# A change to a kernel

A Trainium2 kernel in raw Bass. Each change is traced through the code before it is run; then its result is given, and at the end why.

## The inputs

From the reference program:

~~~python
D_MODEL = 1024
BATCH = 1
SEQ = 256
DEPTH = 1
N_MEM = 256
HEAD_DIM = 64
FOX_HEADS = D_MODEL // HEAD_DIM
FOX_W = FOX_HEADS * HEAD_DIM
SB_HEADS = D_MODEL // HEAD_DIM
SB_W = SB_HEADS * HEAD_DIM
LRU_W = D_MODEL
LRU_BLOCKS = D_MODEL // HEAD_DIM
LRU_BW = LRU_W // LRU_BLOCKS
LRU_CONV = 4
LRU_C = 8.0
MEM_HEADS = 4
MEM_HD = D_MODEL // MEM_HEADS
MEM_W = MEM_HEADS * MEM_HD
N_BRANCH = 4
BRANCH_W = D_MODEL
D_FF = ((8 * D_MODEL // 3 + 255) // 256) * 256
FFN_CONV = 3
Q_BLOCK = 128
EPS = 1e-6
N_IN = 3 * FOX_W + FOX_HEADS + 2 * LRU_W + 3 * SB_W + MEM_W + N_BRANCH * D_MODEL
DEPTH_2 = 2
GRID_W = 64
CTX_LEN = 256
BRANCH_W_2 = 512
NA_HEADS = 8
NA_DH = BRANCH_W_2 // NA_HEADS
NA_WIN_R = 8
NA_WIN_C = 16
DA_HEADS = 4
DA_DH = 64
DA_VD = 2 * DA_DH
DA_QK = DA_HEADS * 2 * DA_DH
GM_GROUPS = 4
GM_CHUNK = 128
GM_GW = BRANCH_W_2 // GM_GROUPS
N_BRANCH_2 = 3
N_EXPERTS = 16
EC_CAPACITY = 2
EXPERT_FF = 1024
ROPE_THETA = 10000.0
ROPE_AXIS = DA_DH // 2
N_MOD = 6
def setup_inputs(seed=0):
    out = dict(first_inputs(seed))
    for name, value in second_inputs(seed + 1).items():
        if name != "x":
            out[name + "_2"] = value
    return out
def setup_inputs(seed=0):
    import zlib
    import numpy as np
    out = dict(_drawn_inputs(seed))
    spreads = {}
    factors = {'attn_norm_g': 5.416,
     'mem_norm_g': 8.0,
     'fox_q_norm_g': 8.0,
     'fox_k_norm_g': 8.0,
     'lru_conv_b': 4.619,
     'lru_b_a': 21.411,
     'lru_b_x': 8.0,
     'mem_q_norm_g': 8.0,
     'mem_k_norm_g': 8.0,
     'b_gate': 8.0,
     'ffn_norm_g': 4.198,
     'ffn_conv_b': 8.0,
     'g_norm1_2': 3.32,
     'g_norm2_2': 4.277,
     'na_rpb_2': 25.742,
     'da_lam_q1_2': 7.172,
     'da_lam_k1_2': 8.0,
     'da_lam_q2_2': 5.335,
     'da_lam_k2_2': 43.196,
     'da_subln_g_2': 25.078,
     'gm_ln_g_2': 5.86,
     'gm_ln_b_2': 8.0,
     'gm_b_s_2': 3.535}
    for name, (base, spread) in spreads.items():
        noise = np.random.default_rng([zlib.crc32(name.encode()), seed]).standard_normal(out[name].shape)
        drawn = base * np.exp(spread * noise) if base else spread * noise
        out[name] = jnp.asarray(drawn.astype(out[name].dtype))
    for name, factor in factors.items():
        out[name] = (out[name] * factor).astype(out[name].dtype)
    return out
~~~

## The kernel

This version passes the check below. Parts that the changes do not touch are left out, as marked.

~~~python
from contextlib import ExitStack, contextmanager
import numpy as np
import concourse.bass as bass
from concourse import mybir
F32 = mybir.dt.float32
F32R = mybir.dt.float32r
ACT = mybir.ActivationFunctionType
ALU = mybir.AluOpType
AX = mybir.AxisListType
P = 128
D = 1024
DC = D // P
T = 256
# ... lines 14 to 16 left out
FF = 2816
FC = FF // P
LAYERS = 2
BW = 512
BC = BW // P
NA_HEADS = BW // HD
EXPERTS = 16
CAP = 2 * T // EXPERTS
MODC = 6 * DC
GRID = 64
# ... lines 27 to 29 left out
R = 4
PIECE = 1024
WORDS = 2 * PIECE
AHEAD = 3
# ... lines 34 to 41 stand in the diff
                  ("sb_add", 2 * T), ("sb_neg", 2 * T), ("cos", T), ("sin", T), ("before", 2 * T),
                  ("slots", CAP), ("head_sum", DC * 16), ("row_sum", 4 * 16)):
    CONSTS[_name] = (_at, _at + _n)
# ... lines 45 to 55 left out
PAR2 = {}
# ... lines 57 to 59 left out
    PAR2[_name] = (_at, _at + _n)
    _at += _n
N_PAR2 = _at
N_PAR = max(N_PAR1, N_PAR2)
TILE = DC * 512
STREAM_WORDS = (6 + 4 + 6 + 6 + 16 + 2 + FC // 2) * TILE + FC * D \
# ... lines 66 to 71 stand in the diff
        self.p = 0
        self.s = 0
        self.g = 0
        self.i = None
        self.pieces_per = 0
# ... lines 77 to 79 left out
    def base(self, kind):
        return self.rounds.get(kind, 0)
    def add(self, kind, n):
        self.rounds[kind] = self.base(kind) + n
# ... lines 84 to 89 stand in the diff
        v = self.g // NB + k
        return v if self.i is None else v + self.i * self.banks_per
def one(i):
    return slice(i, i + 1) if isinstance(i, int) else bass.ds(i, 1)
def span(i, n):
    return slice(i * n, i * n + n) if isinstance(i, int) else bass.ds(i * n, n)
def build(nc, a, out):
    ctx = ExitStack()
    with ctx:
        sb = lambda name, shape: ctx.enter_context(nc.sbuf_tensor(name, shape, F32))
        sem = lambda name: ctx.enter_context(nc.semaphore(name))
        with ExitStack() as place:
            ring = place.enter_context(nc.sbuf_tensor("ring", [P, R, WORDS], F32))
# ... lines 103 to 106 left out
        A = ctx.enter_context(nc.sbuf_tensor("A", [P, 2, DC, 2 * T], F32R))
        AH, AL = A[:, 0], A[:, 1]
# ... lines 109 to 112 left out
        par = sb("par", [P, N_PAR])
        MOD = sb("MOD", [P, MODC, 2])
        gmod = sb("gmod", [P, DC, 2])
        small = sb("small", [P, 64])
        rowst = sb("rowst", [16, 2 * T])
        ps = ctx.enter_context(nc.psum_tensor("ps", [P, 8, 512], F32))
        def cst(name):
            lo, hi = CONSTS[name]
            return const[:, lo:hi]
        def p1(name, c=0, n=1):
            lo = PAR1[name][0] + c
            return par[:, lo:lo + n]
        def p2(name, c=0, n=1):
            lo = PAR2[name][0] + c
            return par[:, lo:lo + n]
        ident = cst("ident")
        ones = cst("ones")
        def wk(at, *shape):
            n = int(np.prod(shape))
            v = WK[:, at:at + n]
            if len(shape) == 1:
                return v
            names = "abcd"[:len(shape)]
            return v.rearrange(f"p ({' '.join(names)}) -> p {' '.join(names)}",
                               **{x: s for x, s in zip(names[1:], shape[1:])})
        def f32(x):
            return x.bitcast(F32)
        landed = [sem(f"landed{s}") for s in range(R)]
        hi_done = [sem(f"hi_done{j}") for j in range(4)]
        lo_done = [sem(f"lo_done{j}") for j in range(4)]
        piece_used = [sem(f"piece_used{j}") for j in range(4)]
        bank_full = [sem(f"bank_full{b}") for b in range(NB)]
        bank_free = [sem(f"bank_free{b}") for b in range(NB)]
# ... lines 146 to 152 left out
        pool_step = sem("pool_step")
# ... lines 154 to 168 left out
        sb_incl = sem("sb_incl")
        sb_logw = sem("sb_logw")
        sb_w = sem("sb_w")
        norm_sq = sem("norm_sq")
        norm_sd = sem("norm_sd")
        norm_r = sem("norm_r")
        x_hi = sem("x_hi")
# ... lines 176 to 188 stand in the diff
        lru_xc = sem("lru_xc")
        lru_ri = sem("lru_ri")
# ... lines 191 to 199 left out
        silu_c = sem("silu_c")
        split_c = sem("split_c")
# ... lines 202 to 206 left out
        aff_exp = sem("aff_exp")
        affinities = sem("affinities")
# ... lines 209 to 221 stand in the diff
            def __call__(self, ins):
                ins.then_inc(self.sem, 1)
                self.n += 1
                self.eng.wait_ge(self.sem, self.n if self.i is None else self.n + self.i * self.per)
        @contextmanager
        def loop(eng, cur, n, pieces=0, banks=0, steps=None, steps_per=0):
            assert pieces % (2 * R) == 0 and banks % NB == 0
            p0, g0, ahead = cur.p, cur.g, cur.s - cur.p
# ... lines 230 to 247 left out
        def split_hi(act, cur):
            j, slot, at = cur.s % 4, cur.s // 2 % R, cur.s % 2 * PIECE
            act.wait_ge(landed[slot], cur.piece_use(cur.s, 1, 16, 2 * R))
            if cur.s >= 4:
                act.wait_ge(piece_used[j], cur.piece_use(cur.s))
            nc.scalar.activation(piece_hi[:, j, :], ring[:, slot, at:at + PIECE], ACT.Copy).then_inc(hi_done[j], 1)
# ... lines 254 to 273 stand in the diff
            nc.tensor.matmul(out_, l[0], r[0], start=first, stop=False)
            nc.tensor.matmul(out_, l[0], r[1], start=False, stop=False)
            return nc.tensor.matmul(out_, l[1], r[0], start=False, stop=last)
        def bank_parts(pe, cur, parts, turn=False):
            b = cur.bank()
            if cur.g >= NB:
                pe.wait_ge(bank_free[b], cur.bank_use())
            for rows, at, n, pairs in parts:
                for k, (l, r) in enumerate(pairs):
                    if turn:
                        last = nc.tensor.transpose(ps[0:rows, b, at:at + n], l, r)
                    else:
                        last = nc.tensor.matmul(ps[0:rows, b, at:at + n], l, r,
                                                start=(k == 0), stop=(k == len(pairs) - 1))
            last.then_inc(bank_full[b], 1)
            cur.g += 1
        def read_bank(eng, cur, mine, op, piece=False):
            b = cur.bank()
            if mine:
                eng.wait_ge(bank_full[b], cur.bank_use(1))
                if piece:
                    eng.sem_inc(piece_used[cur.p % 4], 1)
                op(ps[:, b, :]).then_inc(bank_free[b], 1)
            cur.g += 1
            if piece:
                next_piece(eng, cur)
        def skip_fm(eng, cur, banks, kc=DC):
            for j in range(banks):
                read_bank(eng, cur, False, None, piece=(kc == DC or j % 2 == 1))
        def fm_banks(pe, cur, moving, n, banks, kc=DC, ready=None):
            for c in range(banks):
                b = cur.bank()
                if cur.g >= NB:
                    pe.wait_ge(bank_free[b], cur.bank_use())
                for k in range(kc):
                    block = c * kc + k
                    if block % 8 == 0:
                        hi, lo = piece_of(pe, cur)
# ... lines 312 to 314 left out
                    last = three(ps[:, b, 0:n], (hi[:, at], lo[:, at]), moving(k), k == 0, k == kc - 1)
# ... lines 316 to 338 left out
        def copies(eng, who, cur, dst, banks, n, scale=1.0, func=None, tm=False):
# ... lines 340 to 342 left out
                def op(bank, j=j):
                    if who == "act":
                        return nc.scalar.activation(dst(j), bank[:, 0:n], func or ACT.Copy, scale=scale)
                    return nc.vector.tensor_scalar(dst(j), bank[:, 0:n], scale, None, ALU.mult)
# ... lines 347 to 357 left out
        SQ = wk(0, DC, 2 * T)
# ... lines 359 to 361 left out
        def skip_banks(cur, n):
            cur.g += n
# ... lines 364 to 417 left out
            def product(r):
                pe.wait_ge(att_saved, CREDIT + base + r)
                for a, rows, col, pairs in at["pv"](r):
                    if a < len(chunks):
                        pe.wait_ge(att_copied, CREDIT + cbase + r * len(chunks) + a + 1)
                    for j, (l, m) in enumerate(pairs):
                        last = nc.tensor.matmul(ps[rows, 6 + col // 512, col % 512:col % 512 + T], l, m,
                                                start=(j == 0), stop=(j == len(pairs) - 1))
                last.then_inc(att_y, 1)
# ... lines 427 to 467 left out
            def save(r):
                act.wait_ge(att_y, CREDIT + base + r + 1)
                dst, src = at["save"](r)
                nc.scalar.activation(dst, src, ACT.Copy).then_inc(att_saved, 1)
# ... lines 472 to 534 left out
            def save(r):
                return y[:, r, y0:y0 + T], ps[:, 6, 0:T]
            return dict(n=n, nk=nk, diff=diff, bias=bias, qk=qk, pv=pv, save=save)
        YT = wk(6400 + 6144, 4, DC, T)
        QT, KT, VT = wk(6400, DC, T), wk(6400 + 2048, DC, T), wk(6400 + 4096, TT, D)
# ... lines 540 to 554 left out
                def op(bank, c=c):
                    dst = XT[:, c, col0:col0 + n]
                    if who == "act":
                        return nc.scalar.activation(dst, bank[:, 0:n], ACT.Copy)
                    return nc.vector.tensor_copy(dst, bank[:, 0:n])
                read_bank(eng, cur, (who == "act") == (c % 2 == 0), op)
        def main_norm_pe(pe, cur, n, split=True):
# ... lines 562 to 571 left out
        def main_norm_act(act, cur, steps, n, shift=None, split=True):
# ... lines 573 to 593 left out
        def main_norm_dve(dve, cur, steps, n, gain, shift=None, split=True):
# ... lines 595 to 631 left out
        def head_norm_pe(pe, cur, h, between=lambda: None):
# ... lines 633 to 647 left out
        def head_norm_act(act, cur, steps, h, after_squares=lambda: None, between=lambda: None):
# ... lines 649 to 657 left out
        def qk_written(eng, cur, behind=0):
            for g in (cur.g - behind - 2, cur.g - behind - 1):
                eng.wait_ge(bank_free[g % NB], g // NB + 1)
        def head_norm_dve(dve, cur, steps, h, between=lambda: None):
# ... lines 662 to 672 left out
                def op(bank, c=c):
                    for x, _, cols, gain, _ in h["parts"]:
                        ins = nc.vector.scalar_tensor_tensor(x[:, c, :], x[:, c, :], gain(c), bank[:, cols],
                                                             ALU.mult, ALU.mult)
                    return ins
# ... lines 678 to 685 left out
        def qk_pe(pe, cur, kq=0, kk=0, ready=None):
            fm_banks(pe, cur, in_a(kq)(T), T, DC, ready=ready)
            fm_banks(pe, cur, in_a(kk)(T), T, DC)
        def v_pe(pe, cur, kv=0):
            for _ in range(2):
                tm_tile(pe, cur, kv, TT)
        def qk_read(eng, who, cur, q_scale=1.0):
# ... lines 693 to 745 left out
        def sb_pe(pe, cur):
# ... lines 747 to 754 left out
            def sums(r):
                L = SB_L[r % 2]
# ... lines 757 to 836 left out
                def op(bank, c=c):
                    nc.scalar.activation(LR[:, c, :], bank[:, 0:T], ACT.Sigmoid, bias=p1("b_a", c))
                    return nc.scalar.activation(LI[:, c, :], bank[:, T:2 * T], ACT.Sigmoid, bias=p1("b_x", c))
# ... lines 840 to 883 left out
        def merge_loop(eng, cur, branches, kc, one_branch, steps=None, per=0):
# ... lines 885 to 911 left out
                        def op(bank, j=j):
                            b = {} if bias is None else {"bias": bias(i, 4 * h + j)}
                            return nc.scalar.activation(GATE[:, j, 0:n], bank[:, 0:n], ACT.Sigmoid, **b)
# ... lines 915 to 930 left out
                        def op(bank, j=j):
                            steps(nc.vector.tensor_tensor(GATE[:, j, 0:n], GATE[:, j, 0:n], bank[:, 0:n], ALU.mult))
                            m = MIXT[:, 4 * h + j, 0:n]
                            return nc.vector.tensor_tensor(m, m, GATE[:, j, 0:n], ALU.add)
# ... lines 935 to 948 left out
        def out_dve(dve, cur, n, gain=None):
# ... lines 950 to 953 left out
                    def op(bank, c=c):
                        if gain is None:
                            return nc.vector.tensor_tensor(XT[:, c, 0:n], XT[:, c, 0:n], bank[:, 0:n], ALU.add)
                        for st in range(n // T):
                            tok = slice(st * T, (st + 1) * T)
                            ins = nc.vector.scalar_tensor_tensor(XT[:, c, tok], bank[:, tok], gain(c, st),
                                                                 XT[:, c, tok], ALU.mult, ALU.add)
                        return ins
# ... lines 962 to 969 left out
        def up_loop(eng, cur, tile_, steps=None, per=0):
# ... lines 971 to 984 left out
        def up_dve(dve, cur, steps):
# ... lines 986 to 988 left out
            def tile_(n):
                for j in range(2):
                    f = FH[:, one(2 * n + j), :].squeeze(1)
                    def op(bank, j=j):
                        return nc.vector.tensor_copy(FG_RAW[:, j, :], bank[:, 0:T])
                    read_bank(dve, cur, True, op, piece=True)
                for j in range(2):
# ... lines 996 to 1003 left out
                    nc.vector.scalar_tensor_tensor(f[:, 2:T], FG_RAW[:, j, 0:T - 2], par1("ffn_w", 2 * n + j),
                                                   f[:, 2:T], ALU.mult, ALU.add).then_inc(conv_done, 1)
                    g = cur.g + j
                    dve.wait_ge(bank_full[g % NB], cur.bank_use(1 + g // NB - cur.g // NB))
                    dve.sem_inc(piece_used[cur.p % 4], 1)
# ... lines 1009 to 1011 left out
                    def op(bank, f=f):
                        return nc.vector.tensor_tensor(f, f, bank[:, 0:T], ALU.mult)
# ... lines 1014 to 1035 left out
            down_read(act, cur, None)
        def down_dve(dve, cur):
            split_x_dve(dve, cur, [(FH[:, s, :], FHR[:, 0, s, :], FHR[:, 1, s, :]) for s in FGROUPS])
# ... lines 1039 to 1117 stand in the diff
            steps(nc.vector.tensor_scalar(gmod[:, :, :], MOD[:, which * DC:(which + 1) * DC, :], 1.0, None, ALU.add))
            steps(nc.vector.tensor_tensor(gmod[:, :, :], gmod[:, :, :], gb, ALU.mult))
        def proj2_pe(pe, cur, nq, ready=None, between=lambda: None):
# ... lines 1121 to 1124 left out
        def proj2_read(eng, who, cur, nq, between=lambda: None):
# ... lines 1126 to 1145 left out
                    def op(bank, c=c):
                        return nc.vector.tensor_tensor(ROT[:, c, :], bank[:, 0:T], cst("sin"), ALU.mult)
# ... lines 1148 to 1196 left out
        def gmlp_mix_pe(pe, cur, tt, layer):
# ... lines 1198 to 1201 left out
            for m in range(tt):
                g = cur.g - tt
                pe.wait_ge(bank_free[g % NB], g // NB + 1)
                bank_parts(pe, cur, [(P, c * P, P, [(GU[:, m, c * P:(c + 1) * P], ident)]) for c in range(BC)], turn=True)
        def gmlp_mix_dve(dve, cur, steps, tt):
            for m in range(tt):
                def op(bank, m=m):
                    for g in range(4):
                        u = GU[:, m, g * P:(g + 1) * P]
                        ins = nc.vector.scalar_tensor_tensor(u, bank[:, g * P:(g + 1) * P], p2("b_s", g), u,
                                                             ALU.add, ALU.mult)
                    return ins
                read_bank(dve, cur, True, op)
            skip_banks(cur, tt)
        def gmlp_mix_act(act, cur, tt):
            skip_banks(cur, tt)
# ... lines 1218 to 1224 stand in the diff
        PH = wk(18432, 4, EXPERTS * CAP)
# ... lines 1226 to 1235 stand in the diff
            tt = 2 * st
            wr = p2("w_router", 0, DC * 16).rearrange("p (k e) -> p k e", k=DC)
            bank_parts(pe, cur, [(P, m * 16, 16, [(HF[:, k, m * P:(m + 1) * P], wr[:, k, :]) for k in range(DC)])
# ... lines 1239 to 1243 left out
            pe.wait_ge(affinities, cur.base("route") + 1)
            bank_parts(pe, cur, [(16, m * P, P, [(AFF[:, m, :], ident)]) for m in range(tt)], turn=True)
            g = cur.g - 1
            pe.wait_ge(bank_free[g % NB], g // NB + 1)
            for e in range(EXPERTS):
                bank_parts(pe, cur, [(P, 0, st * T, [(sel[:, e, :], AFFT[:, 0:st * T])])])
            pe.wait_ge(onehot, 2 * cur.base("route") + 1)
# ... lines 1251 to 1256 left out
            pe.wait_ge(onehot, 2 * cur.base("route") + 2)
# ... lines 1258 to 1262 left out
        def route_act(act, cur, steps, st):
            tt = 2 * st
            act.wait_ge(aff_logits, cur.base("route") + 1)
# ... lines 1266 to 1272 left out
            for m in range(tt):
                if m == 0:
                    act.wait_ge(bank_free[(cur.g - 1) % NB], (cur.g - 1) // NB + 1)
                nc.scalar.activation(H2_HI[:, m, :], H2[:, m, :], ACT.Copy).then_inc(h2_hi, 1)
# ... lines 1277 to 1283 stand in the diff
                        GT[:, s, 2 * half:2 * half + 2, :], bank.rearrange("p (g t) -> p g t", g=2), ACT.Copy))
            cur.add("route", 1)
        def route_pool(pool, cur, st):
            for m in range(2 * st):
# ... lines 1288 to 1293 stand in the diff
            aux = AUX[:, 0:tt]
            wide = lambda x: x.unsqueeze(2).to_broadcast([P, tt, 16])
            g = cur.g
            dve.wait_ge(bank_full[g % NB], g // NB + 1)
# ... lines 1298 to 1301 left out
            dve.wait_ge(aff_exp, cur.base("route") + 1)
            steps(nc.vector.tensor_reduce(aux, aff, AX.X, ALU.add))
            steps(nc.vector.reciprocal(aux, aux))
            nc.vector.tensor_tensor(aff, aff, wide(aux), ALU.mult).then_inc(affinities, 1)
            dve.wait_ge(affinities, cur.base("route") + 1)
            skip_banks(cur, 2 * tt + 1)
            before = cst("before").rearrange("p (m t) -> p m t", m=2)
            for e in range(EXPERTS):
                if e >= 2:
                    dve.wait_ge(bank_free[(cur.g - 2) % NB], (cur.g - 2) // NB + 1)
                def op(bank, e=e):
                    for s in range(st):
                        for m in range(2):
                            row, av = bank[:, s * T:(s + 1) * T], AFF[:, 2 * s + m, e:e + 1]
# ... lines 1316 to 1324 left out
            dve.wait_ge(bank_free[(cur.g - 1) % NB], (cur.g - 1) // NB + 1)
# ... lines 1326 to 1328 left out
            ph = PH.rearrange("p m (e s) -> p m e s", e=EXPERTS)
            for m in range(tt):
                ins = nc.vector.tensor_tensor(one_hot[:, m], slots, RANKS[:, 0, m, :].unsqueeze(2).to_broadcast([P, EXPERTS, CAP]),
                                              ALU.is_equal)
# ... lines 1333 to 1339 stand in the diff
            for m in range(tt):
                ins = nc.vector.tensor_tensor(ph[:, m], f32(one_hot[:, m]), AFF[:, m, :].unsqueeze(2).to_broadcast([P, EXPERTS, CAP]),
                                              ALU.mult)
# ... lines 1343 to 1481 stand in the diff
                                     for s in range(st)])
        def scatter_dve(dve, cur, st):
            for c in range(DC):
                def op(bank, c=c):
                    for s in range(st):
                        tok = slice(s * T, (s + 1) * T)
                        ins = nc.vector.scalar_tensor_tensor(XT[:, c, tok], bank[:, tok], MOD[:, 5 * DC + c, s:s + 1],
                                                             XT[:, c, tok], ALU.mult, ALU.add)
                    return ins
# ... lines 1491 to 1509 left out
        def _(sp):
            def load(t, j):
                sp.dma_start(ring[:, j, :], a["stream"][one(t)].rearrange("a p w -> (a p) w")).then_inc(landed[j], 16)
# ... lines 1513 to 1518 left out
            with sp.Fori(0, N_SLOTS // R - 1) as i:
                for j in range(R):
                    q = 2 * j + 1
                    sp.wait_ge(piece_used[q % 4], i * 2 + (q // 4 + 1))
# ... lines 1523 to 1796 left out
        def _(pool):
# ... lines 1798 to 1822 left out
            pool.dma_start(par[:, 0:N_PAR2], a["par2"][0]).then_inc(loads, 16)
# ... lines 1824 to 1826 left out
            for layer in range(LAYERS):
# ... lines 1828 to 1846 left out
                barrier(pool, cur)
                barrier(pool, cur)
# ... lines 1849 to 1855 stand in the diff
                if layer < LAYERS - 1:
                    pool.dma_start(par[:, 0:N_PAR2], a["par2"][layer + 1]).then_inc(loads, 16)
# ... lines 1858 to 1864 left out
def _rows(w):
    return w.reshape(-1, P, w.shape[1]).transpose(1, 0, 2)
def _stream(x):
    parts = []
    def put(w):
        parts.append(w.reshape(P, -1))
    def tm(w, lo, hi):
        w = _rows(w)
        for c in range(lo, hi, 512):
            put(w[:, :, c:c + 512])
# ... lines 1875 to 1892 left out
    fm(x["w_out"][0], 0, D)
    for j in range(FC // 2):
        fm(x["w_up"][0], j * 256, (j + 1) * 256)
# ... lines 1896 to 1902 stand in the diff
        for n in range(3):
            for h in range(2):
                lo = 8 * BW + n * D + h * 512
                fm(w, lo, lo + 512)
# ... lines 1907 to 1917 stand in the diff
    for w in parts:
        while w.shape[1]:
# ... lines 1920 to 1923 left out
def _constants():
# ... lines 1925 to 1930 left out
    row = (i[:, None] + P * np.arange(2)[None, :])
# ... lines 1932 to 1938 left out
    place = np.where((f < 32)[:, None], (t // GRID)[None, :], (t % GRID)[None, :]).astype(np.float32)
# ... lines 1940 to 1956 left out
    for name, (lo, hi) in CONSTS.items():
# ... lines 1958 to 1961 left out
def _params(table, values, n):
    par = np.zeros((P, n), np.float32)
    for name, (lo, hi) in table.items():
# ... lines 1965 to 2022 left out
~~~

## The check

Each version is built for the chip and then run in the instruction-level simulator with its race detector on. The run must end, and the outputs must be finite and agree with the reference within bounds. A version can fail by a data race, a semaphore race, a deadlock, NaN or inf, wrong values, a read of memory that it has not written, or a refusal by the build. The simulator fills memory that was never written with NaN and refuses most reads of bytes that still belong to an earlier tile. The race detector takes semaphore waits and drains, with what follows from them, as order. Queue order serves between TensorE's matmuls and transposes, except in the row-tile case below; on another engine it does not order a compute instruction's write after an earlier compute instruction's read, whatever the distance. It also counts as data races, when nothing orders them, two engines on one PSUM bank and 32-partition quadrant, reads included; two matmuls from different row tiles of one tiling mode into one bank and quadrant; and two Pool instructions in which different Q7 cores both read or both write the same 16 partitions, the cores being counted from each operand's start partition. A wait on an engine's compute instruction covers its earlier compute instructions. Most reads of SBUF or PSUM bytes last written under another tensor's name are refused, padding included.

## Change 1, to the kernel above

~~~diff
--- before.py
+++ after.py
@@ -34,8 +34,6 @@
 NB = 8
 CREDIT = 4
 WK_WORDS = 20736
-XS_CHUNK = 3 * 64
-XS_WORDS = DC * XS_CHUNK
 CONSTS = {}
 _at = 0
 for _name, _n in (("ident", P), ("tri", P), ("ones", P), ("swap", P), ("causal", 2 * T),
@@ -66,6 +64,17 @@
     + LAYERS * ((12 + 8) * TILE + 3 * 2 * (TILE + BC * 512) + (2 + 6 * EXPERTS) * TILE)
 N_SLOTS = STREAM_WORDS // WORDS + 2
 assert STREAM_WORDS % WORDS == 0
+ADA_PIECES = 12 * TILE // PIECE
+EXPERT_PIECES = 6 * TILE // PIECE
+PIECES = STREAM_WORDS // PIECE
+LAYER_PIECES = (PIECES - ((6 + 4 + 6 + 6 + 16 + 2 + FC // 2) * TILE + FC * D) // PIECE) // LAYERS
+RAW = np.zeros(PIECES + 64, bool)
+for _l in range(LAYERS):
+    _lo = PIECES - (LAYERS - _l) * LAYER_PIECES
+    RAW[_lo:_lo + ADA_PIECES] = True
+    RAW[_lo + LAYER_PIECES - EXPERTS * EXPERT_PIECES:_lo + LAYER_PIECES] = True
+RAW_BEFORE = np.concatenate([[0], np.cumsum(RAW)])
+assert ADA_PIECES % 8 == 0 and EXPERT_PIECES % 8 == 0
 class Cursor:
     def __init__(self, who):
         self.who = who
@@ -84,6 +93,9 @@
     def piece_use(self, piece, k=0, unit=1, period=4):
         v = unit * (piece // period + k)
         return v if self.i is None else v + self.i * (unit * (self.pieces_per // period))
+    def split_use(self, piece, k=0):
+        v = (piece - int(RAW_BEFORE[piece])) // 4 + k
+        return v if self.i is None else v + self.i * (self.pieces_per // 4)
     def bank(self):
         return self.g % NB
     def bank_use(self, k=0):
@@ -176,13 +188,12 @@
         x_lo = sem("x_lo")
         y_hi = sem("y_hi")
         y_lo = sem("y_lo")
-        moe_staged = sem("moe_staged")
         moe_h = sem("moe_h")
+        moe_g = sem("moe_g")
         moe_silu = sem("moe_silu")
         moe_hid = sem("moe_hid")
         moe_turned = sem("moe_turned")
         moe_copied = sem("moe_copied")
-        moe_split = sem("moe_split")
         moe_y = sem("moe_y")
         moe_saved = [sem(f"moe_saved{h}") for h in range(2)]
         lam_prod = sem("lam_prod")
@@ -209,13 +220,13 @@
         h2_hi = sem("h2_hi")
         h2_lo = sem("h2_lo")
         onehot = sem("onehot")
+        no_context = sem("no_context")
         conv_done = sem("conv_done")
         silu_done = sem("silu_done")
         gate_used = sem("gate_used")
         looped = [att_scores, att_nmax, att_read, att_exp, att_probs, att_turned, att_copied,
                   att_y, att_saved, sb_y, sb_saved, sb_z, sb_abs, sb_ln, sb_l,
-                  sb_incl, sb_logw, sb_w, moe_staged, moe_h, moe_silu, moe_hid, moe_turned, moe_copied,
-                  moe_split, moe_y, *moe_saved]
+                  sb_incl, sb_logw, sb_w]
         class Steps:
             def __init__(self, eng, sem):
                 self.eng, self.sem, self.n, self.i, self.per = eng, sem, 0, None, 0
@@ -254,20 +265,40 @@
             cur.s += 1
         def split_lo(dve, cur):
             j, slot, at = cur.s % 4, cur.s // 2 % R, cur.s % 2 * PIECE
-            dve.wait_ge(hi_done[j], cur.piece_use(cur.s, 1))
+            dve.wait_ge(hi_done[j], cur.split_use(cur.s, 1))
             nc.vector.tensor_tensor(ring_lo[:, slot, at:at + PIECE], ring[:, slot, at:at + PIECE],
                                     f32(piece_hi[:, j, :]), ALU.subtract).then_inc(lo_done[j], 1)
             cur.s += 1
         def next_piece(eng, cur, n=1):
             for _ in range(n):
                 cur.p += 1
+                if RAW[cur.s]:
+                    cur.s += 1
+                    continue
                 if cur.who == "act":
                     split_hi(eng, cur)
                 if cur.who == "dve":
                     split_lo(eng, cur)
+        def raw_piece(pe, cur):
+            slot, at = cur.p // 2 % R, cur.p % 2 * PIECE
+            assert RAW[cur.p]
+            pe.wait_ge(landed[slot], 16 * (cur.p // (2 * R) + 1))
+            cur.p += 1
+            return ring[:, slot, at:at + PIECE]
+        def raw_used(ins, cur):
+            ins.then_inc(piece_used[(cur.p - 1) % 4], 1)
+        def past_raw(eng, cur, n):
+            cur.p += n
+            while cur.s < cur.p + AHEAD:
+                if RAW[cur.s]:
+                    cur.s += 1
+                elif cur.who == "act":
+                    split_hi(eng, cur)
+                else:
+                    split_lo(eng, cur)
         def piece_of(pe, cur):
             j, slot, at = cur.p % 4, cur.p // 2 % R, cur.p % 2 * PIECE
-            pe.wait_ge(lo_done[j], cur.piece_use(cur.p, 1))
+            pe.wait_ge(lo_done[j], cur.split_use(cur.p, 1))
             cur.p += 1
             return piece_hi[:, j, :], ring_lo[:, slot, at:at + PIECE]
         def three(out_, l, r, first, last):
@@ -1039,79 +1070,70 @@
             def read(c):
                 return lambda bank: nc.vector.tensor_tensor(XT[:, c, 0:T], XT[:, c, 0:T], bank[:, 0:T], ALU.add)
             down_read(dve, cur, read)
-        cs = small[:, 40:56].rearrange("p (k s) -> p k s", k=DC)
-        AF = A.rearrange("p a k t -> p (a k t)")
-        ROWS = wk(0, 4, 512)
-        def split_place(at):
-            v = AF[:, at:at + XS_WORDS].rearrange("p (k c) -> p k c", k=DC)
-            return v[:, :, 0:64], v[:, :, 64:128]
-        def stationary(at, k):
-            at = at + k * XS_CHUNK
-            return AF[:, at:at + P], AF[:, at + 64:at + 64 + P]
-        CS_HI, CS_LO = split_place(0)
-        def rows_tile(pe, cur, xs, bank):
-            for j in range(4):
-                hi, lo = piece_of(pe, cur)
-                for q in range(2):
-                    k, w = 2 * j + q, slice(q * 512, q * 512 + 512)
-                    last = three(ps[:, bank, :], xs(k), (hi[:, w], lo[:, w]), k == 0, k == DC - 1)
-                if j < 3:
-                    last.then_inc(piece_used[(cur.p - 1) % 4], 1)
-            return last
+        ROWS = wk(0, 3, 512)
+        CS = wk(2048, DC, 32)
         def ada_pe(pe, cur):
             pe.wait_ge(split_c, cur.base("ada") + 1)
-            with loop(pe, cur, 3, pieces=16, banks=8):
-                rows_in = {}
-                def product(j):
-                    b = cur.bank()
-                    if cur.g >= NB:
-                        pe.wait_ge(bank_free[b], cur.bank_use())
-                    rows_tile(pe, cur, lambda k: stationary(0, k), b).then_inc(bank_full[b], 1)
-                    rows_in[j] = b, cur.bank_use(1)
-                    cur.g += 1
-                def turn(j):
-                    b, use = rows_in[j]
-                    pe.wait_ge(bank_free[b], use)
-                    bank_parts(pe, cur, [(P, 2 * c, 2, [(ROWS[0:2, j, c * P:(c + 1) * P], ident[0:2, 0:2])])
-                                         for c in range(4)])
-                product(0)
-                for j in range(1, 4):
-                    product(j)
-                    turn(j - 1)
-                turn(3)
+            filled = []
+            def product(g):
+                b = cur.bank()
+                if cur.g >= NB:
+                    pe.wait_ge(bank_free[b], cur.bank_use())
+                for k in range(DC):
+                    if k == 1 and g > 0:
+                        pe.wait_ge(bank_free[filled[g - 1][0]], filled[g - 1][1])
+                    for q in range(4):
+                        if q % 2 == 0:
+                            piece = raw_piece(pe, cur)
+                        last = nc.tensor.matmul(ps[32 * q:32 * q + 32, b, :], CS[:, k, :],
+                                                piece[:, q % 2 * 512:q % 2 * 512 + 512], start=(k == 0), stop=(k == DC - 1))
+                        if q % 2 == 1 and (k, q) != (DC - 1, 3):
+                            raw_used(last, cur)
+                last.then_inc(bank_full[b], 1)
+                filled.append((b, cur.bank_use(1)))
+                cur.g += 1
+            def turn(g):
+                b, use = filled[g]
+                pe.wait_ge(bank_free[b], use)
+                bank_parts(pe, cur, [(P, c * P, P, [(ROWS[:, g, c * P:(c + 1) * P], ident)]) for c in range(4)], turn=True)
+            product(0)
+            product(1)
+            turn(0)
+            product(2)
+            turn(1)
+            turn(2)
             cur.add("ada", 1)
         def ada_act(act, cur, layer):
             act.wait_ge(loads, 16 * LOADS["par"][layer])
-            nc.scalar.activation(cs, p2("c", 0, 2 * DC).rearrange("p (k s) -> p k s", k=DC), ACT.Silu)\
-                .then_inc(silu_c, 1)
-            act.wait_ge(silu_c, 2 * cur.base("ada") + 1)
-            nc.scalar.activation(CS_HI[:, :, 0:2], cs, ACT.Copy).then_inc(silu_c, 1)
-            with loop(act, cur, 3, pieces=16, banks=8):
-                for _ in range(16):
-                    next_piece(act, cur)
-                skip_banks(cur, 8)
+            act.wait_ge(silu_c, cur.base("ada") + 1)
+            nc.scalar.activation(CS[:, :, 0:2], p2("c", 0, 2 * DC).rearrange("p (k s) -> p k s", k=DC), ACT.Silu)\
+                .then_inc(split_c, 1)
+            skip_banks(cur, 6)
+            past_raw(act, cur, ADA_PIECES)
             cur.add("ada", 1)
         def ada_dve(dve, cur, steps, layer):
+            nc.vector.memset(CS[:, :, :], 0.0).then_inc(silu_c, 1)
             dve.wait_ge(loads, 16 * LOADS["par"][layer])
-            dve.wait_ge(silu_c, 2 * cur.base("ada") + 2)
-            nc.vector.tensor_tensor(CS_LO[:, :, 0:2], cs, f32(CS_HI[:, :, 0:2]), ALU.subtract).then_inc(split_c, 1)
-            with loop(dve, cur, 3, pieces=16, banks=8) as i:
-                def rows(j):
-                    next_piece(dve, cur, 3)
-                    read_bank(dve, cur, True, lambda bank: nc.vector.tensor_copy(ROWS[0:2, j, :], bank[0:2, :]),
-                              piece=True)
-                def add_bias(j):
-                    def op(bank):
-                        lo = i * 16 + 4 * j
-                        b = par[:, bass.ds(lo + PAR2["b_ada"][0], 4)].unsqueeze(2).to_broadcast([P, 4, 2])
-                        return nc.vector.tensor_tensor(MOD[:, bass.ds(lo, 4), :],
-                                                       bank[:, 0:8].rearrange("p (c s) -> p c s", c=4), b, ALU.add)
-                    read_bank(dve, cur, True, op)
-                rows(0)
-                for j in range(1, 4):
-                    rows(j)
-                    add_bias(j - 1)
-                add_bias(3)
+            pieces = ADA_PIECES // 3
+            def rows(g):
+                cur.p += pieces - 1
+                read_bank(dve, cur, True, lambda bank: nc.vector.tensor_copy(ROWS[:, g, :], bank))
+                dve.sem_inc(piece_used[cur.p % 4], 1)
+                cur.p += 1
+            def add_bias(g):
+                def op(bank):
+                    lo = PAR2["b_ada"][0] + 16 * g
+                    b = par[:, lo:lo + 16].rearrange("p (q c) -> p c q", q=4).unsqueeze(3).to_broadcast([P, 4, 4, 2])
+                    mod = MOD[:, 16 * g:16 * g + 16, :].rearrange("p (q c) s -> p c q s", q=4)
+                    return nc.vector.tensor_tensor(mod, bank.rearrange("p (c q r) -> p c q r", c=4, q=4)[:, :, :, 0:2], b, ALU.add)
+                read_bank(dve, cur, True, op)
+            rows(0)
+            rows(1)
+            add_bias(0)
+            rows(2)
+            add_bias(1)
+            add_bias(2)
+            past_raw(dve, cur, 0)
             cur.add("ada", 1)
         def gmod_dve(dve, steps, g, which):
             gb = p2(g, 0, DC).unsqueeze(2).to_broadcast([P, DC, 2])
@@ -1218,7 +1240,7 @@
             for m in range(tt):
                 read_bank(act, cur, True, lambda bank, m=m: nc.scalar.activation(
                     Y2[:, 2, :, m * P:(m + 1) * P], bank.rearrange("p (c t) -> p c t", c=BC), ACT.Copy))
-        XIN = wk(0, DC, 2, EXPERTS * CAP)
+        XIN = wk(0, DC, EXPERTS, 2, CAP)
         YE = wk(8192, 2, 4, D)
         H2 = wk(8192, 4, D)
         GT = wk(16384, 2, 4, T)
@@ -1226,10 +1248,8 @@
         AFF = small[:, 0:64].rearrange("p (m e) -> p m e", m=4)
         H2_HI, H2_LO = (A[:, j].rearrange("p k t -> p (k t)").rearrange("p (m d) -> p m d", m=4) for j in range(2))
         ONE = WKR[:, 18432:18432 + 4 * EXPERTS * CAP].rearrange("p (m e) -> p m e", m=4)
-        XS_AT = [0, XS_WORDS]
-        HIDT_AT = 2 * XS_WORDS
-        HIDT_HI, HIDT_LO = split_place(HIDT_AT)
-        SG, HID = wk(18432, 2, 512), wk(18432 + 1024, 2, 512)
+        HID, SG = wk(18432, 2, 512), wk(18432 + 1024, 512)
+        HIDT = wk(18432 + 1536, 4, P)
         CMP, RANKS, AUX = wk(16384, 2, 8, T), wk(4096, 2, 4, EXPERTS), wk(4224, 8)
         AFFT = rowst
         def route_pe(pe, cur, st):
@@ -1277,7 +1297,8 @@
             skip_banks(cur, EXPERTS)
             for s in range(st):
                 for c in range(DC):
-                    read_bank(act, cur, c % 2 == 0, lambda bank, s=s, c=c: nc.scalar.activation(XIN[:, c, s, :], bank, ACT.Copy))
+                    read_bank(act, cur, c % 2 == 0, lambda bank, s=s, c=c: nc.scalar.activation(
+                        XIN[:, c, :, s, :], bank.rearrange("p (e i) -> p e i", e=EXPERTS), ACT.Copy))
             for s in range(st):
                 for half in range(2):
                     read_bank(act, cur, True, lambda bank, s=s, half=half: nc.scalar.activation(
@@ -1288,6 +1309,10 @@
                 pool.wait_ge(h2_hi, cur.base("h2") + m + 1)
                 nc.gpsimd.tensor_tensor(H2_LO[:, m, :], H2[:, m, :], f32(H2_HI[:, m, :]), ALU.subtract).then_inc(h2_lo, 1)
             cur.add("h2", 2 * st)
+            if st == 1:
+                pool.wait_ge(onehot, 2 * cur.base("route") + 1)
+                nc.gpsimd.memset(XIN[:, :, :, 1, :], 0.0).then_inc(no_context, 1)
+            cur.add("route", 1)
         def route_dve(dve, cur, steps, st):
             tt = 2 * st
             aff = AFF[:, 0:tt, :]
@@ -1333,7 +1358,8 @@
             ins.then_inc(onehot, 1)
             for s in range(st):
                 for c in range(DC):
-                    read_bank(dve, cur, c % 2 == 1, lambda bank, s=s, c=c: nc.vector.tensor_copy(XIN[:, c, s, :], bank))
+                    read_bank(dve, cur, c % 2 == 1, lambda bank, s=s, c=c: nc.vector.tensor_copy(
+                        XIN[:, c, :, s, :], bank.rearrange("p (e i) -> p e i", e=EXPERTS)))
             for b in range(NB):
                 last = cur.g - 1 - (cur.g - 1 - b) % NB
                 dve.wait_ge(bank_full[b], last // NB + 1)
@@ -1343,139 +1369,97 @@
             ins.then_inc(onehot, 1)
             skip_banks(cur, 2 * st)
             cur.add("route", 1)
-        HB = [0, 2]
-        def experts(eng, cur, one_expert, steps=None, per=0):
-            with loop(eng, cur, EXPERTS // 4, pieces=96, steps=steps, steps_per=per) as i:
-                for j in range(4):
-                    one_expert(i, j, cur.base("moe") + j + i * 4)
+        ROWS_E = 2 * CAP
+        def halves_pe(pe, cur, lhs, bank, k):
+            piece = raw_piece(pe, cur)
+            for n in range(2):
+                last = nc.tensor.matmul(ps[64 * n:64 * n + 64, bank, :], lhs, piece[:, n * 512:n * 512 + 512],
+                                        start=(k == 0), stop=(k == DC - 1))
+            if k < DC - 1:
+                raw_used(last, cur)
+            return last
+        def experts_pe(pe, cur, st):
+            e0 = cur.base("moe")
+            if st == 1:
+                pe.wait_ge(no_context, 1)
+            for e in range(EXPERTS):
+                n = e0 + e
+                h1, h3 = 2 * (e % 2), 2 * (e % 2) + 1
+                if n >= 2:
+                    pe.wait_ge(moe_hid, n - 1)
+                for k in range(DC):
+                    if k == 3 and e > 0:
+                        pe.wait_ge(moe_saved[0], n)
+                    last = halves_pe(pe, cur, XIN[:, k, e].rearrange("p s i -> p (s i)"), h1, k)
+                last.then_inc(moe_h, 1)
+                for k in range(DC):
+                    if k == 3:
+                        pe.wait_ge(moe_silu, n + 1)
+                    last = halves_pe(pe, cur, XIN[:, k, e].rearrange("p s i -> p (s i)"), h3, k)
+                last.then_inc(moe_g, 1)
+                pe.wait_ge(moe_hid, n + 1)
+                if n >= 2:
+                    pe.wait_ge(moe_copied, n - 1)
+                for c in range(4):
+                    last = nc.tensor.transpose(ps[:, 4 + e % 2, c * P:(c + 1) * P], HID[:, e % 2, c * P:(c + 1) * P], ident)
+                last.then_inc(moe_turned, 1)
+                pe.wait_ge(moe_copied, n + 1)
+                if n >= 2:
+                    pe.wait_ge(moe_saved[0], n - 1)
+                    pe.wait_ge(moe_saved[1], n - 1)
+                for k in range(DC):
+                    at = k // 4 * 64
+                    last = halves_pe(pe, cur, HIDT[:, k % 4, at:at + 64], 6 + e % 2, k)
+                last.then_inc(moe_y, 1)
             cur.add("moe", EXPERTS)
-        def experts_pe(pe, cur, st):
-            rows = CAP * st
-            def turn(e, h):
-                pe.wait_ge(moe_hid, CREDIT + 2 * e + h + 1)
-                pe.wait_ge(moe_split, CREDIT + 2 * e + h - 1)
-                for c in range(4):
-                    last = nc.tensor.matmul(ps[:, 4 + h, c * rows:(c + 1) * rows],
-                                            HID[0:rows, h, c * P:(c + 1) * P], ident[0:rows, 0:rows],
-                                            start=True, stop=True)
-                last.then_inc(moe_turned, 1)
-            def down(n, j):
-                hi, lo = piece_of(pe, cur)
-                for q in range(2):
-                    k, w = 2 * j + q, slice(q * 512, q * 512 + 512)
-                    last = three(ps[:, 6 + n, :], stationary(HIDT_AT, k), (hi[:, w], lo[:, w]), k == 0, k == DC - 1)
-                if j < 3:
-                    last.then_inc(piece_used[(cur.p - 1) % 4], 1)
-                else:
-                    last.then_inc(moe_y, 1)
-            def one_expert(i, j, e):
-                xs = lambda k: stationary(XS_AT[j % 2], k)
-                pe.wait_ge(moe_staged, CREDIT + e + 1)
-                for h in range(2):
-                    pe.wait_ge(moe_hid, CREDIT + 2 * e + h - 1)
-                    rows_tile(pe, cur, xs, HB[h]).then_inc(piece_used[(cur.p - 1) % 4], 1)
-                    if h == 1:
-                        turn(e, 0)
-                    rows_tile(pe, cur, xs, HB[h] + 1).then_inc(moe_h, 1)
-                pe.wait_ge(moe_split, CREDIT + 2 * e + 1)
-                pe.wait_ge(moe_saved[0], CREDIT + e)
-                down(0, 0)
-                down(0, 1)
-                turn(e, 1)
-                pe.wait_ge(moe_saved[1], CREDIT + e)
-                down(1, 0)
-                down(1, 1)
-                pe.wait_ge(moe_split, CREDIT + 2 * e + 2)
-                down(0, 2)
-                down(0, 3)
-                down(1, 2)
-                down(1, 3)
-            experts(pe, cur, one_expert)
+        def save_expert(e, s, half, copy):
+            row = CAP * (e % 4)
+            return copy(YE[row:row + CAP, s, e // 4, half * 512:half * 512 + 512],
+                        ps[64 * half + CAP * s:64 * half + CAP * (s + 1), 6 + e % 2, :])
         def experts_act(act, cur, st):
-            rows = CAP * st
-            def silu(e, h):
-                act.wait_ge(moe_h, CREDIT + 2 * e + h + 1)
-                act.sem_inc(piece_used[(cur.p - 1) % 4], 1)
-                act.wait_ge(moe_hid, CREDIT + 2 * e + h - 1)
-                nc.scalar.activation(SG[0:rows, h, :], ps[0:rows, HB[h], :], ACT.Silu).then_inc(moe_silu, 1)
-            def copy_turned(e, h):
-                act.wait_ge(moe_turned, CREDIT + 2 * e + h + 1)
-                act.wait_ge(moe_y, CREDIT + 2 * e)
-                nc.scalar.activation(HIDT_HI[:, 4 * h:4 * h + 4, 0:rows],
-                                     ps[:, 4 + h, 0:4 * rows].rearrange("p (c s) -> p c s", c=4), ACT.Copy)\
-                    .then_inc(moe_copied, 1)
-            def one_expert(i, j, e):
-                next_piece(act, cur, 7)
-                cur.p += 1
-                silu(e, 0)
-                split_hi(act, cur)
-                next_piece(act, cur, 5)
-                copy_turned(e, 0)
-                next_piece(act, cur, 2)
-                cur.p += 1
-                silu(e, 1)
-                split_hi(act, cur)
-                next_piece(act, cur, 1)
-                copy_turned(e, 1)
-                next_piece(act, cur, 6)
-                cur.p += 1
-                act.wait_ge(moe_y, CREDIT + 2 * e + 2)
-                act.sem_inc(piece_used[(cur.p - 1) % 4], 1)
+            e0, p0 = cur.base("moe"), cur.p
+            def save(e):
+                act.wait_ge(moe_y, e0 + e + 1)
                 for s in range(st):
-                    ins = nc.scalar.activation(YE[CAP * j:CAP * (j + 1), s, one(i), 512:1024],
-                                               ps[CAP * s:CAP * (s + 1), 7:8, :], ACT.Copy)
+                    ins = save_expert(e, s, 1, lambda to, of: nc.scalar.activation(to, of, ACT.Copy))
                 ins.then_inc(moe_saved[1], 1)
-                split_hi(act, cur)
-            experts(act, cur, one_expert)
+            for e in range(EXPERTS):
+                n = e0 + e
+                act.wait_ge(moe_h, n + 1)
+                act.sem_inc(piece_used[(p0 + 24 * e + 7) % 4], 1)
+                if n >= 1:
+                    act.wait_ge(moe_hid, n)
+                nc.scalar.activation(SG, ps[:, 2 * (e % 2), :], ACT.Silu).then_inc(moe_silu, 1)
+                if e > 0:
+                    save(e - 1)
+                act.wait_ge(moe_turned, n + 1)
+                if n >= 1:
+                    act.wait_ge(moe_y, n)
+                nc.scalar.activation(HIDT, ps[:, 4 + e % 2, :].rearrange("p (c s) -> p c s", c=4), ACT.Copy).then_inc(moe_copied, 1)
+            save(EXPERTS - 1)
+            past_raw(act, cur, EXPERTS * EXPERT_PIECES)
+            cur.add("moe", EXPERTS)
         def experts_dve(dve, cur, st):
-            rows = CAP * st
-            def gate(e, h):
-                dve.wait_ge(moe_silu, CREDIT + 2 * e + h + 1)
-                dve.wait_ge(moe_turned, CREDIT + 2 * e + h - 1)
-                nc.vector.tensor_tensor(HID[0:rows, h, :], SG[0:rows, h, :], ps[0:rows, HB[h] + 1, :], ALU.mult)\
-                    .then_inc(moe_hid, 1)
-            def split_turned(e, h):
-                dve.wait_ge(moe_copied, CREDIT + 2 * e + h + 1)
-                k = slice(4 * h, 4 * h + 4)
-                nc.vector.tensor_tensor(HIDT_LO[:, k, 0:rows],
-                                        ps[:, 4 + h, 0:4 * rows].rearrange("p (c s) -> p c s", c=4),
-                                        f32(HIDT_HI[:, k, 0:rows]), ALU.subtract).then_inc(moe_split, 1)
-            def one_expert(i, j, e):
-                next_piece(dve, cur, 7)
-                gate(e, 0)
-                next_piece(dve, cur, 6)
-                split_turned(e, 0)
-                next_piece(dve, cur, 2)
-                gate(e, 1)
-                next_piece(dve, cur, 2)
-                split_turned(e, 1)
-                next_piece(dve, cur, 4)
-                cur.p += 1
-                dve.wait_ge(moe_y, CREDIT + 2 * e + 1)
-                dve.sem_inc(piece_used[(cur.p - 1) % 4], 1)
+            e0, p0 = cur.base("moe"), cur.p
+            def save(e):
+                dve.wait_ge(moe_y, e0 + e + 1)
+                dve.sem_inc(piece_used[(p0 + 24 * e + 23) % 4], 1)
                 for s in range(st):
-                    ins = nc.vector.tensor_copy(YE[CAP * j:CAP * (j + 1), s, one(i), 0:512],
-                                                ps[CAP * s:CAP * (s + 1), 6:7, :])
+                    ins = save_expert(e, s, 0, nc.vector.tensor_copy)
                 ins.then_inc(moe_saved[0], 1)
-                split_lo(dve, cur)
-                next_piece(dve, cur, 2)
-            experts(dve, cur, one_expert)
-        def experts_pool(pool, cur, steps, st):
-            def one_expert(i, j, e):
-                pool.wait_ge(moe_h, CREDIT + 2 * e - 2)
-                hi, lo = split_place(XS_AT[j % 2])
-                place = bass.ds(i * (4 * CAP) + j * CAP, CAP)
-                for s in range(st):
-                    ins = nc.gpsimd.tensor_copy(hi[:, :, CAP * s:CAP * (s + 1)], XIN[:, :, s, place])
-                steps(ins)
-                pool.sem_inc(pool_step, 1)
-                steps.n += 1
-                for s in range(st):
-                    to = slice(CAP * s, CAP * (s + 1))
-                    ins = nc.gpsimd.tensor_tensor(lo[:, :, to], XIN[:, :, s, place], f32(hi[:, :, to]), ALU.subtract)
-                ins.then_inc(moe_staged, 1)
-                cur.p += 24
-            experts(pool, cur, one_expert, steps=steps, per=8)
+            for e in range(EXPERTS):
+                n = e0 + e
+                if e > 0:
+                    save(e - 1)
+                dve.wait_ge(moe_g, n + 1)
+                dve.sem_inc(piece_used[(p0 + 24 * e + 15) % 4], 1)
+                dve.wait_ge(moe_silu, n + 1)
+                if n >= 2:
+                    dve.wait_ge(moe_turned, n - 1)
+                nc.vector.tensor_tensor(HID[:, e % 2, :], SG, ps[:, 2 * (e % 2) + 1, :], ALU.mult).then_inc(moe_hid, 1)
+            save(EXPERTS - 1)
+            past_raw(dve, cur, EXPERTS * EXPERT_PIECES)
+            cur.add("moe", EXPERTS)
         def scatter_pe(pe, cur, st):
             for c in range(DC):
                 bank_parts(pe, cur, [(P, s * T, T, [(YE[:, s, g, c * P:(c + 1) * P], GT[:, s, g, :]) for g in range(4)])
@@ -1849,7 +1833,7 @@
                 barrier(pool, cur)
                 route_pool(pool, cur, n // T)
                 barrier(pool, cur)
-                experts_pool(pool, cur, steps, n // T)
+                cur.p += EXPERTS * EXPERT_PIECES
                 barrier(pool, cur)
                 barrier(pool, cur)
                 n_loads += 4
@@ -1896,7 +1880,9 @@
         fm(x["w_up"][0], FF + j * 256, FF + (j + 1) * 256)
     fm(x["w_down"][0], 0, D)
     for l in range(LAYERS):
-        tm(x["w_ada_2"][l], 0, 6 * D)
+        w = _rows(x["w_ada_2"][l])
+        for c in range(0, 6 * D, 2048):
+            put(w[:, :, c:c + 2048])
         w = x["w_in_2"][l]
         for at, f in ((4, fm), (0, fm), (1, tm), (5, fm), (2, fm), (3, tm), (6, tm), (7, tm)):
             f(w, at * BW, (at + 1) * BW)
@@ -1907,11 +1893,8 @@
                 fm(x["w_branch_2"][l, n], h * 512, h * 512 + 512)
         fm(x["w_out_2"][l], 0, D)
         for e in range(EXPERTS):
-            for h in range(2):
-                tm(x["w_e1_2"][l, e], h * 512, h * 512 + 512)
-                tm(x["w_e3_2"][l, e], h * 512, h * 512 + 512)
-            for h in range(2):
-                tm(x["w_e2_2"][l, e][h * 512:(h + 1) * 512], 0, D)
+            for name in ("w_e1_2", "w_e3_2", "w_e2_2"):
+                put(_rows(x[name][l, e]))
     assert sum(w.shape[1] for w in parts) == STREAM_WORDS, (sum(w.shape[1] for w in parts), STREAM_WORDS)
     stream = np.zeros((N_SLOTS, P, WORDS), np.float32)
     at = 0
~~~

### Trace

1. Hunks in order.
 - XS constants go.
 - RAW, RAW_BEFORE, ADA_PIECES and LAYER_PIECES arrive.
 - split_use counts hi_done/lo_done without raw pieces.
 - moe_staged and moe_split go; moe_g and no_context come; the moe semaphores leave `looped`, so they lose CREDIT.
 - raw_piece, raw_used and past_raw: PE reads ring directly after `landed`.
 - ada: fp32 matmuls into four 32-partition strips of one bank, three products, three transposes; ROWS, CS in WK.
 - XIN is re-laid as (c, e, s, i); new HID, SG, HIDT.
 - Route copies, Pool memset of XIN's second set for st == 1.
 - Experts unrolled on banks 0-7.
 - The host stream is repacked.

2. RAW table. TILE = 4096, so a tile is 4 pieces. The first part is 51*4096 + 22528 = 231424 words = 226 pieces. A layer is 520192 words = 508 pieces; the total is 1242. Layer 0: ada 226..273, then 76 split pieces 274..349 (32 + 36 + 8), experts 350..733. Layer 1: 734..781, 782..857, 858..1241. This matches the order in `_stream`: ada, w_in_2, gates and branches, w_out_2, experts.

3. Does split_use count rightly when a raw run starts at 226, which is 2 mod 4? Runs are 48 and 384 long, multiples of 4, so a later piece keeps its residue. Piece 274: (274-48)//4 = 56, and pieces 2, 6, ..., 222 with j = 2 number 56. It agrees. The static `RAW[cur.s]` test would be wrong inside a loop whose last trip runs into a raw run. The 22 down pieces cannot be a loop (pieces % 8), and the 8 out pieces stand between merge and experts; their bodies are partly left out.

4. ada banks. PE fills in the order product 0, 1, turn 0, product 2, turn 1, 2: six uses. DVE: rows(0), rows(1), add_bias(0), rows(2), add_bias(1), add_bias(2): the same six. ACT skips 6. The strips take lhs [128, 32], output partitions 32q: different column tiles, one row tile, each strip a whole quadrant, so `start` at k == 0 clears only its own bits. CS columns 2..31 hold zeros from `memset`, ordered by silu_c then split_c. So all 128 rows of ROWS are finite.

5. Values in ada: column 512q + 128c + p of group g lands in bank column c*128 + 32q + s. The view `(c q r)` with r in 0:2 pairs it with MOD index 16g + 4q + c. Correct.

6. Who increments piece_used in ada? Product g takes 16 pieces, 226+16g on. PE increments all but the last by `raw_used`. DVE increments the last. The lines in `rows` are:
`read_bank(dve, cur, True, lambda bank: nc.vector.tensor_copy(ROWS[:, g, :], bank))`
`dve.sem_inc(piece_used[cur.p % 4], 1)`.
For g = 0 the piece is 241, semaphore piece_used[1], due value 61. The next piece of that residue is 245 = 242 + 3, which product(1) finishes at k = 1, q = 3, by PE itself.

7. Is PE's increment for 245 ordered after DVE's for 241? The only candidate is `if k == 1 and g > 0: pe.wait_ge(bank_free[...], ...)`. That bank_free is incremented by the `tensor_copy`, inside read_bank, and the `sem_inc` stands after it in the DVE stream. A wait on the copy covers instructions before it, not the one behind it. In the shared path read_bank(piece=True) the `sem_inc` precedes `op(...).then_inc(bank_free)`, so there the same wait would cover it. Here it does not. The bank_free wait guarding reuse (`cur.g >= NB`) concerns an older fill. Turn 0 comes only after product 1. Nothing closes it.

8. Does anyone wait on the value concerned? SP waits `piece_used[q % 4]` for odd pieces: 241 is odd, so the refill of its slot (120, index 0) waits for piece_used[1] >= 61. DVE's increment or PE's increment for 245 can each supply the 61st count. Could SP's wait hold PE back from 245? Slot 122 is another of the four ring slots and is loaded ahead, depending on slot 118's pieces only. PE reaches 245 without SP's wait on 241. So two unordered increments from different engines can meet that wait. The same recurs at g = 2 (257 against 261), and in layer 1.

9. After rows(2), piece 273 is followed in its residue by 277. ACT's split_hi of 277 waits for piece_used[1] >= 69, which needs 273's count, so that hand-over is closed.

10. Experts, the same question. Piece +7 by ACT: `sem_inc` precedes the Silu that raises moe_silu, and PE waits moe_silu before k = 3 of w_e3, piece +11. Closed. Piece +15 by DVE precedes the gate, moe_hid, moe_turned, moe_copied, which PE awaits before +16. Closed. Piece +23 by DVE precedes moe_saved[0], awaited at k == 3 of the next expert, +27. Closed. So the experts put the increment ahead of the signalling instruction in each place, unlike `rows`.

11. Experts' buffers. SG: ACT waits moe_hid n. HID[e%2]: DVE waits moe_turned n-1. HIDT: ACT waits moe_y n. Banks 0-3: PE waits moe_hid n-1, which follows both readers. Banks 4, 5: moe_copied n-1. Banks 6, 7: both moe_saved. ACT reads partitions 64 up, DVE below 64: different quadrants, which the Trainium skill's PSUM page allows at once. First trip e = 0: h1, silu, h3, gate, turn, copy, down, no cycle; at e = 1 DVE runs save(0) before the gate. Trip 15 ends with save(15).

12. Space and mapping: HIDT ends at 19968 + 512 = 20480, under 20736. Transposed column 64*half + r of chunk c is ff chunk 4*half + c, matching `k // 4 * 64` and `k % 4`.

13. The Pool memset for st == 1 covers half of RANKS at 4096, the words of m = 2 and 3, which st == 1 does not use. It waits for `onehot`, raised after the last RANKS read; the new `cur.add("route", 1)` keeps Pool's base right. PE's no_context wait is met.

14. Weighing. Arithmetic, PSUM and expert hand-offs close. What remains is `rows`: its `sem_inc` behind the copy that signals bank_free, so piece_used[1] has unordered increments from DVE and PE before SP's wait. It stands on every schedule, since it is a missing order, and it is met in layer 0's ada. Values would probably come out right, as the ring data is already consumed by then. The forecast is a semaphore race; the doubt is whether the detector counts these two increments as unordered.

Verdict before the run: it fails with a semaphore race (chance of passing: 20 in 100).

### Result

The version failed with a semaphore race.

~~~text
SemaphoreRace: PE (I-4738) increments semaphore 113:piece_used1 from 61 to 62 and is not ordered after SP (I-19722)'s wait for it >= 61, which can be met by DVE (I-17477) (incremented it to 61) and also by this update: on hardware the wait may pass after either.
~~~

## Trying a fix

Steps 6 to 8 found this fault. For g = 0, `rows` returns piece 241 on piece_used1 by DVE (I-17477), the 61st count, behind the copy that frees the bank. PE (I-4738) returns 245, the 62nd, unordered with SP's wait. The increment must precede the copy, as `read_bank` with `piece=True` does.

~~~diff
--- before.py
+++ after.py
@@ -1118,7 +1118,5 @@
             def rows(g):
                 cur.p += pieces - 1
-                read_bank(dve, cur, True, lambda bank: nc.vector.tensor_copy(ROWS[:, g, :], bank))
-                dve.sem_inc(piece_used[cur.p % 4], 1)
-                cur.p += 1
+                read_bank(dve, cur, True, lambda bank: nc.vector.tensor_copy(ROWS[:, g, :], bank), piece=True)
             def add_bias(g):
                 def op(bank):
~~~

The shared path waits for bank_full, increments piece_used and only then copies, so PE's bank_free wait at k == 1 now covers DVE's count before 245 and 261. `next_piece` moves cur.p by the same one and cur.s only from 229 to 232, inside the raw run, so no split is issued and `past_raw` still ends at 277. The totals stay. The risk is a second fault in the untested expert or route hand-offs, some resting on left-out lines. Chance of passing: 76 in 100.

The patched version passed the check.

The pass confirms that the increment placed before the copy closes the race and that no second fault shows; the patched version was not run on a chip. The patch cures the missing order and gives up nothing of the change. "The increment must precede the copy" is too strong: a PE wait on `piece_used[1]` for the count of 241, ahead of its increment for 245, would supply the order too.

## Why change 1 failed

The rule is in the message: a wait for at least a count races with an increment that can meet it in place of one it counts and that is ordered neither after the wait nor after the increments it counts. Before the change each product in ada took 4 pieces, of which DVE returned the last, so within ada DVE alone raised `piece_used[1]` and its own program order kept the counts apart. The change gave each product 16 pieces and left all but the last to PE, so the place of DVE's `sem_inc` came to matter.

Harm on a chip is doubtful. PE itself consumed 241 before reaching 245 (matmuls complete in program order, per the Trainium skill's TensorE page), so an early pass would still find the slot's data read.

The trace in hindsight. The forecast before the run was right, by the right cause. Steps 6 to 8 decided it, and they hold. Step 3 rested partly on left-out loop bodies, and said so. The result settles the closing doubt, whether the detector counts the two increments as unordered: it does. The patched version, which keeps the expert code, agrees with step 10's finding that the increments there precede the signalling instruction.

To carry over. When one engine hands over a counting semaphore that another engine also increments, check that the other engine's increment is ordered after the wait, or after the increments that the wait counts. A `sem_inc` placed before the instruction whose signal the other engine waits for gives that order, and so does a wait on the counting semaphore itself; a wait on an instruction does not cover a `sem_inc` placed behind it.
